# Delta-rule stage: the triangular-inverse levels below the last run on 32×32 diagonal blocks, with a cleared PSUM area and a separate output for the last level

A Trainium2 kernel in raw Bass, reviewed for correctness before it was run.

## The reference

~~~python
import math
import jax, jax.numpy as jnp
from jax import lax
import numpy as np
D_MODEL = 1024
BATCH = 1
SEQ = 2048
DEPTH = 1
N_META = 16
MLA_HEADS = 4
QK_NOPE_DIM = 128
QK_ROPE_DIM = 64
QK_HEAD_DIM = QK_NOPE_DIM + QK_ROPE_DIM
V_HEAD_DIM = 128
Q_LORA_RANK = 256
KV_LORA_RANK = 256
ROPE_THETA = 10000.0
Q_BLOCK = 128
DN_HEADS = 4
DN_HEAD_DIM = 128
DN_WIDTH = DN_HEADS * DN_HEAD_DIM
DN_CONV_WIDTH = 4
DN_CHUNK = 64
MIX_WIDTH = MLA_HEADS * V_HEAD_DIM + DN_WIDTH
IN_COLS = Q_LORA_RANK + KV_LORA_RANK + QK_ROPE_DIM + 3 * DN_WIDTH + DN_WIDTH + 2 * DN_HEADS
D_FF = 2816
FFN_CONV_WIDTH = 3
NORM_EPS = 1e-6
kernel_name = "hymba_mla_gdn_convglu_layer"
def _rmsnorm(x, w):
    xf = x.astype(jnp.float32)
    y = xf * lax.rsqrt(jnp.mean(xf * xf, axis=-1, keepdims=True) + NORM_EPS)
    return (y * w.astype(jnp.float32)).astype(x.dtype)
def _l2norm(x):
    return x * lax.rsqrt(jnp.sum(x * x, axis=-1, keepdims=True) + NORM_EPS)
def _causal_dwconv(x, w):
    width, channels = w.shape
    return lax.conv_general_dilated(
        x, w[:, None, :].astype(x.dtype), window_strides=(1,),
        padding=[(width - 1, 0)], dimension_numbers=("NWC", "WIO", "NWC"),
        feature_group_count=channels)
def _rope(x, pos):
    half = x.shape[-1] // 2
    inv_freq = ROPE_THETA ** (-jnp.arange(half, dtype=jnp.float32) / half)
    ang = pos.astype(jnp.float32)[:, None] * inv_freq[None, :]
    cos = jnp.cos(ang)[None, :, None, :]
    sin = jnp.sin(ang)[None, :, None, :]
    xf = x.astype(jnp.float32)
    x1, x2 = xf[..., :half], xf[..., half:]
    return jnp.concatenate([x1 * cos - x2 * sin, x1 * sin + x2 * cos], axis=-1).astype(x.dtype)
def _causal_attention(q, k, v):
    B, H, L, dq = q.shape
    dv = v.shape[-1]
    nb = -(-L // Q_BLOCK)
    Lp = nb * Q_BLOCK
    pad = ((0, 0), (0, 0), (0, Lp - L), (0, 0))
    q, k, v = jnp.pad(q, pad), jnp.pad(k, pad), jnp.pad(v, pad)
    scale = 1.0 / math.sqrt(dq)
    q_blocks = q.reshape(B, H, nb, Q_BLOCK, dq).transpose(2, 0, 1, 3, 4)
    key_pos = jnp.arange(Lp)
    def one_block(args):
        qb, start = args
        s = jnp.einsum("bhqd,bhkd->bhqk", qb, k).astype(jnp.float32) * scale
        q_pos = start + jnp.arange(Q_BLOCK)
        mask = key_pos[None, :] <= q_pos[:, None]
        p = jax.nn.softmax(jnp.where(mask, s, -jnp.inf), axis=-1)
        return jnp.einsum("bhqk,bhkd->bhqd", p.astype(v.dtype), v)
    out = lax.map(one_block, (q_blocks, jnp.arange(nb) * Q_BLOCK))
    return out.transpose(1, 2, 0, 3, 4).reshape(B, H, Lp, dv)[:, :, :L]
def _mla(q_lat, kv_lat, k_pe, pos, q_a_norm_w, w_q_b, kv_a_norm_w, w_kv_b,
         q_norm_w, k_norm_w, mla_out_norm_w):
    B, L, _ = q_lat.shape
    q = (_rmsnorm(q_lat, q_a_norm_w) @ w_q_b).reshape(B, L, MLA_HEADS, QK_HEAD_DIM)
    kv = (_rmsnorm(kv_lat, kv_a_norm_w) @ w_kv_b).reshape(B, L, MLA_HEADS, QK_NOPE_DIM + V_HEAD_DIM)
    k_nope, v = kv[..., :QK_NOPE_DIM], kv[..., QK_NOPE_DIM:]
    k = jnp.concatenate(
        [k_nope, jnp.broadcast_to(k_pe[:, :, None, :], (B, L, MLA_HEADS, QK_ROPE_DIM))], axis=-1)
    q = _rmsnorm(q, q_norm_w)
    k = _rmsnorm(k, k_norm_w)
    q = jnp.concatenate([q[..., :QK_NOPE_DIM], _rope(q[..., QK_NOPE_DIM:], pos)], axis=-1)
    k = jnp.concatenate([k[..., :QK_NOPE_DIM], _rope(k[..., QK_NOPE_DIM:], pos)], axis=-1)
    o = _causal_attention(q.transpose(0, 2, 1, 3), k.transpose(0, 2, 1, 3), v.transpose(0, 2, 1, 3))
    o = _rmsnorm(o.transpose(0, 2, 1, 3), mla_out_norm_w)
    return o.reshape(B, L, MLA_HEADS * V_HEAD_DIM)
def _chunk_gated_delta_rule(q, k, v, g, beta):
    B, H, T, dk = q.shape
    dv = v.shape[-1]
    C = DN_CHUNK
    N = T // C
    q = q * (1.0 / math.sqrt(dk))
    q = q.reshape(B, H, N, C, dk)
    k = k.reshape(B, H, N, C, dk)
    v = v.reshape(B, H, N, C, dv)
    g = jnp.cumsum(g.reshape(B, H, N, C), axis=-1)
    beta = beta.reshape(B, H, N, C)
    tri = jnp.tril(jnp.ones((C, C), dtype=bool))
    strict = jnp.tril(jnp.ones((C, C), dtype=jnp.float32), -1)
    decay = jnp.exp(jnp.where(tri, g[..., :, None] - g[..., None, :], -jnp.inf))
    k_beta = k * beta[..., None]
    v_beta = v * beta[..., None]
    a_strict = jnp.einsum("bhnid,bhnjd->bhnij", k_beta, k) * decay * strict
    eye = jnp.eye(C, dtype=jnp.float32)
    t_inv = lax.linalg.triangular_solve(
        eye + a_strict, jnp.broadcast_to(eye, a_strict.shape),
        left_side=True, lower=True, unit_diagonal=True)
    u = jnp.einsum("bhnij,bhnjd->bhnid", t_inv, v_beta)
    w = jnp.einsum("bhnij,bhnjd->bhnid", t_inv, k_beta * jnp.exp(g)[..., None])
    qk = jnp.einsum("bhnid,bhnjd->bhnij", q, k) * decay
    def step(S, inp):
        q_c, k_c, u_c, w_c, g_c, qk_c = inp
        v_new = u_c - jnp.einsum("bhcd,bhde->bhce", w_c, S)
        o = (jnp.einsum("bhcd,bhde->bhce", q_c * jnp.exp(g_c)[..., None], S)
             + jnp.einsum("bhij,bhje->bhie", qk_c, v_new))
        g_last = g_c[..., -1]
        S = (S * jnp.exp(g_last)[..., None, None]
             + jnp.einsum("bhcd,bhce->bhde", k_c * jnp.exp(g_last[..., None] - g_c)[..., None], v_new))
        return S, o
    to_scan = lambda t: jnp.moveaxis(t, 2, 0)
    S0 = jnp.zeros((B, H, dk, dv), jnp.float32)
    _, o = lax.scan(step, S0, (to_scan(q), to_scan(k), to_scan(u), to_scan(w), to_scan(g), to_scan(qk)))
    return jnp.moveaxis(o, 0, 2).reshape(B, H, T, dv)
def _gated_deltanet(qkv, z, a, b, dn_conv_w, dn_A_log, dn_dt_bias, dn_out_norm_w):
    B, L, _ = qkv.shape
    qkv = jax.nn.silu(_causal_dwconv(qkv, dn_conv_w)).astype(jnp.float32)
    heads = lambda t: t.reshape(B, L, DN_HEADS, DN_HEAD_DIM).transpose(0, 2, 1, 3)
    q = _l2norm(heads(qkv[..., :DN_WIDTH]))
    k = _l2norm(heads(qkv[..., DN_WIDTH:2 * DN_WIDTH]))
    v = heads(qkv[..., 2 * DN_WIDTH:])
    beta = jax.nn.sigmoid(b.astype(jnp.float32)).transpose(0, 2, 1)
    g = (-jnp.exp(dn_A_log.astype(jnp.float32))
         * jax.nn.softplus(a.astype(jnp.float32) + dn_dt_bias.astype(jnp.float32))).transpose(0, 2, 1)
    pad = (-N_META) % DN_CHUNK
    p4 = ((0, 0), (0, 0), (pad, 0), (0, 0))
    p3 = ((0, 0), (0, 0), (pad, 0))
    o = _chunk_gated_delta_rule(jnp.pad(q, p4), jnp.pad(k, p4), jnp.pad(v, p4),
                                jnp.pad(g, p3), jnp.pad(beta, p3))[:, :, pad:]
    o = _rmsnorm(o.transpose(0, 2, 1, 3), dn_out_norm_w)
    o = o * jax.nn.silu(z.reshape(B, L, DN_HEADS, DN_HEAD_DIM).astype(jnp.float32))
    return o.reshape(B, L, DN_WIDTH).astype(qkv.dtype if False else z.dtype)
def _conv_glu(h, w_gate, w_up, ffn_conv_w, ffn_conv_b, w_down):
    gate = _causal_dwconv(h @ w_gate, ffn_conv_w) + ffn_conv_b
    return (jax.nn.silu(gate) * (h @ w_up)) @ w_down
def setup_inputs(seed: int = 0) -> dict:
    key = jax.random.key(seed)
    ks = jax.random.split(key, 26)
    f32 = jnp.float32
    nrm = lambda k, shape, scale: jax.random.normal(k, shape, f32) * scale
    gain = lambda k, shape: 1.0 + 0.02 * jax.random.normal(k, shape, f32)
    Ld = DEPTH
    dt = jnp.exp(jax.random.uniform(ks[14], (Ld, DN_HEADS), f32, math.log(1e-3), math.log(1e-1)))
    return {
        "x": nrm(ks[0], (BATCH, SEQ, D_MODEL), 1.0),
        "meta_tokens": nrm(ks[1], (N_META, D_MODEL), 1.0),
        "attn_norm_w": gain(ks[2], (Ld, D_MODEL)),
        "w_in": nrm(ks[3], (Ld, D_MODEL, IN_COLS), D_MODEL ** -0.5),
        "q_a_norm_w": gain(ks[4], (Ld, Q_LORA_RANK)),
        "w_q_b": nrm(ks[5], (Ld, Q_LORA_RANK, MLA_HEADS * QK_HEAD_DIM), Q_LORA_RANK ** -0.5),
        "kv_a_norm_w": gain(ks[6], (Ld, KV_LORA_RANK)),
        "w_kv_b": nrm(ks[7], (Ld, KV_LORA_RANK, MLA_HEADS * (QK_NOPE_DIM + V_HEAD_DIM)), KV_LORA_RANK ** -0.5),
        "q_norm_w": gain(ks[8], (Ld, QK_HEAD_DIM)),
        "k_norm_w": gain(ks[9], (Ld, QK_HEAD_DIM)),
        "mla_out_norm_w": gain(ks[10], (Ld, V_HEAD_DIM)),
        "dn_conv_w": nrm(ks[11], (Ld, DN_CONV_WIDTH, 3 * DN_WIDTH), DN_CONV_WIDTH ** -0.5),
        "dn_A_log": jnp.log(jax.random.uniform(ks[12], (Ld, DN_HEADS), f32, 1.0, 16.0)),
        "dn_dt_bias": dt + jnp.log(-jnp.expm1(-dt)),
        "dn_out_norm_w": gain(ks[13], (Ld, DN_HEAD_DIM)),
        "w_out": nrm(ks[15], (Ld, MIX_WIDTH, D_MODEL), MIX_WIDTH ** -0.5),
        "ffn_norm_w": gain(ks[16], (Ld, D_MODEL)),
        "w_gate": nrm(ks[17], (Ld, D_MODEL, D_FF), D_MODEL ** -0.5),
        "w_up": nrm(ks[18], (Ld, D_MODEL, D_FF), D_MODEL ** -0.5),
        "ffn_conv_w": nrm(ks[19], (Ld, FFN_CONV_WIDTH, D_FF), FFN_CONV_WIDTH ** -0.5),
        "ffn_conv_b": nrm(ks[20], (Ld, D_FF), 0.01),
        "w_down": nrm(ks[21], (Ld, D_FF, D_MODEL), D_FF ** -0.5),
    }
def reference(x, meta_tokens, attn_norm_w, w_in, q_a_norm_w, w_q_b, kv_a_norm_w, w_kv_b,
              q_norm_w, k_norm_w, mla_out_norm_w, dn_conv_w, dn_A_log, dn_dt_bias,
              dn_out_norm_w, w_out, ffn_norm_w, w_gate, w_up, ffn_conv_w, ffn_conv_b, w_down):
    B = x.shape[0]
    meta = jnp.broadcast_to(meta_tokens[None].astype(x.dtype), (B, N_META, D_MODEL))
    h = jnp.concatenate([meta, x], axis=1)
    L = h.shape[1]
    pos = jnp.arange(L, dtype=jnp.int32)
    c1 = Q_LORA_RANK
    c2 = c1 + KV_LORA_RANK
    c3 = c2 + QK_ROPE_DIM
    c4 = c3 + 3 * DN_WIDTH
    c5 = c4 + DN_WIDTH
    c6 = c5 + DN_HEADS
    for l in range(DEPTH):
        u = _rmsnorm(h, attn_norm_w[l])
        proj = u @ w_in[l]
        q_lat, kv_lat, k_pe = proj[..., :c1], proj[..., c1:c2], proj[..., c2:c3]
        dn_qkv, dn_z = proj[..., c3:c4], proj[..., c4:c5]
        dn_a, dn_b = proj[..., c5:c6], proj[..., c6:]
        y_mla = _mla(q_lat, kv_lat, k_pe, pos, q_a_norm_w[l], w_q_b[l], kv_a_norm_w[l], w_kv_b[l],
                     q_norm_w[l], k_norm_w[l], mla_out_norm_w[l])
        y_dn = _gated_deltanet(dn_qkv, dn_z, dn_a, dn_b, dn_conv_w[l], dn_A_log[l], dn_dt_bias[l],
                               dn_out_norm_w[l])
        mixed = jnp.concatenate([y_mla, y_dn], axis=-1)
        h = h + mixed @ w_out[l]
        h = h + _conv_glu(_rmsnorm(h, ffn_norm_w[l]), w_gate[l], w_up[l], ffn_conv_w[l],
                          ffn_conv_b[l], w_down[l])
    return h[:, N_META:]
_drawn_inputs = setup_inputs
def setup_inputs(seed=0):
    import zlib
    import numpy as np
    out = dict(_drawn_inputs(seed))
    spreads = {}
    factors = {'q_a_norm_w': 4.972,
     'kv_a_norm_w': 2.909,
     'q_norm_w': 4.541,
     'k_norm_w': 4.69,
     'mla_out_norm_w': 11.256,
     'dn_out_norm_w': 21.721,
     'ffn_norm_w': 4.694,
     'ffn_conv_b': 27.318}
    for name, (base, spread) in spreads.items():
        noise = np.random.default_rng([zlib.crc32(name.encode()), seed]).standard_normal(out[name].shape)
        drawn = base * np.exp(spread * noise) if base else spread * noise
        out[name] = __import__('jax').numpy.asarray(drawn.astype(out[name].dtype))
    for name, factor in factors.items():
        out[name] = (out[name] * factor).astype(out[name].dtype)
    return out
~~~

## The kernel before

This version passed the check below.

Parts that the change does not touch are left out, as marked.

~~~python
import collections
from contextlib import ExitStack
import numpy as np
import concourse.bass as bass
from concourse import mybir
F32 = mybir.dt.float32
F32R = mybir.dt.float32r
ALU = mybir.AluOpType
ACT = mybir.ActivationFunctionType
AX = mybir.AxisListType
P = 128
SEQ = 2048
N_META = 16
L = N_META + SEQ
TILES = -(-L // P)
LP = TILES * P
D = 1024
KD = D // P
HEADS = 4
NOPE, ROPE, VD = 128, 64, 128
QK = NOPE + ROPE
HALF = ROPE // 2
LORA = 256
DNW = 512
CHUNK = 64
DN_PAD = (-N_META) % CHUNK
CHUNKS = (DN_PAD + L) // CHUNK
C_KPE = 2 * LORA
C_QKV = C_KPE + ROPE
C_Z = C_QKV + 3 * DNW
C_AB = C_Z + DNW
TOKW = 2 * LORA + DNW + ROPE + 2 * HEADS
D_FF = 2816
FT = D_FF // P
EPS = 1e-6
OUT_EARLY, OUT_SPLIT = 4, 3
OUT_STEPS = ("eps_set", "z_exp", "z_one", "squared", "summed", "log", "rooted", "gated", "yg_ready", "mixed", "turned", "m_half",
             "m_ready")
QW, KVW = HEADS * QK, HEADS * (NOPE + VD)
# ... lines 40 to 78 left out
class Room:
    def __init__(self, nc, ctx, stage, side="left"):
        self.nc, self.ctx, self.stage, self.side, self.made = nc, ctx, stage, side, []
    def sb(self, name, shape, dt=F32):
        return self.ctx.enter_context(self.nc.sbuf_tensor(f"{self.stage}_{name}", shape, dt, side=self.side))
    def ps(self, name, shape, dt=F32):
        return self.ctx.enter_context(self.nc.psum_tensor(f"{self.stage}_{name}", shape, dt))
    def sem(self, name):
        self.made.append(self.nc.alloc_semaphore(f"{self.stage}_{name}"))
# ... lines 88 to 100 left out
def stage_project(nc, A, S):
    with ExitStack() as ctx:
        r = Room(nc, ctx, "pj")
        PIECE = 368
        COLUMNS = ((0, 0, PIECE), (1, PIECE, PIECE), (2, 2 * PIECE, TOKW - 2 * PIECE))
# ... lines 106 to 122 left out
        LAT_TILE = TILES - 4
# ... lines 124 to 134 left out
        def _(sp):
# ... lines 136 to 148 left out
            for k in range(KD):
                w = A["w_in"][0, k * P:k * P + P, :]
                for to, of, n in ((0, 0, 2 * LORA), (2 * LORA, C_Z, DNW), (2 * LORA + DNW, C_KPE, ROPE),
                                  (2 * LORA + DNW + ROPE, C_AB, 2 * HEADS)):
                    sp.dma_start(w_raw[k][:, to:to + n], w[:, of:of + n]).then_inc(w_loaded[k], 16)
            def store(t, s, u):
                cols = slice(t * P, t * P + P)
# ... lines 156 to 161 left out
            def load_latents(t, s, u):
                if t == 3:
                    for i, to in enumerate(S["q_lat"]):
                        sp.wait_ge(tok_stored[i], 16)
                        sp.dma_start(to[:, :], S["tok"][i * P:i * P + P, 0:2 * LORA]).then_inc(S["q_lat_loaded"][i], 16)
            plain(TILES, (2, lambda t, s, u: load(t, s, u) if t >= 2 else None), (0, store), (-1, store_tok), (0, load_latents))
            for s in range(2):
# ... lines 169 to 171 left out
        def _(pool):
# ... lines 173 to 192 left out
            for j in range(PAIRS):
# ... lines 194 to 196 left out
                if j:
                    pool.wait_ge(td_stored, 16 * j)
                pool.tensor_tensor(to[:, 0, :], b12, b11, ALU.subtract).then_inc(combined, 1)
                pool.tensor_tensor(to[:, 2, :], b22, b12, ALU.subtract).then_inc(combined, 1)
                pool.wait_ge(combined, 4 * j + 1)
                pool.tensor_tensor(to[:, 1, :], b22, to[:, 0, :], ALU.subtract).then_inc(combined, 1)
                pool.wait_ge(combined, 4 * j + 3)
                pool.tensor_tensor(to[:, 3, :], b21, to[:, 1, :], ALU.subtract).then_inc(combined, 1)
                pool.wait_ge(combined, 4 * j + 4)
                pool.dma_start(S["td"][:, j, :, :].rearrange("m p n -> p m n"), to[:, :, :]).then_inc(td_stored, 16)
                if j == 2:
                    load_next()
# ... lines 209 to 214 left out
        def _(act):
# ... lines 216 to 234 left out
            def back(t):
# ... lines 236 to 239 left out
                act.activation(tok[s][:, 0:2 * PIECE].rearrange("p (b n) -> p b n", b=2), pP[s][:, 0:2, 0:PIECE], ACT.Copy)
                act.activation(tok[s][:, 2 * PIECE:TOKW], pP[s][:, 2, 0:TOKW - 2 * PIECE], ACT.Copy).then_inc(tok_ready[s], 1)
            def latents():
                act.wait_ge(S["q_lat_loaded"][0], 16)
# ... lines 244 to 382 left out
def stage_qkv(nc, A, S):
    with ExitStack() as ctx:
        r = Room(nc, ctx, "qkv")
        KPE_RING = 6
# ... lines 387 to 435 left out
        W_PARTS = (slice(0, QW), slice(QW, QW + KVW))
        block = ctx.enter_context(nc.Block())
        @block.sync
        def _(sp):
# ... lines 440 to 450 left out
            def store(t, s, u):
# ... lines 452 to 454 left out
                for x, to in ((qx, S["qT"]), (kx, S["kT"])):
                    sp.dma_start(to[:, 0:NOPE, cols].rearrange("h d t -> d h t"), x[s][:, 0:4, :]).then_inc(stored[s], 16)
                    for odd in range(2):
                        rows = slice(odd * ROPE, odd * ROPE + ROPE)
# ... lines 459 to 508 left out
        def _(act):
# ... lines 510 to 545 left out
            def heads(t, s, u):
                act.wait_ge(q_multiplied[s], u + 1)
                if u:
                    act.wait_ge(scaled[s], u)
                act.activation(q[s][:, :, :].rearrange("p h d -> p (h d)"), pQ[:, 0:QW], ACT.Copy).then_inc(q_out[s], 1)
                act.wait_ge(multiplied[s], u + 1)
                if u:
# ... lines 553 to 566 left out
            def out(t, s, u):
# ... lines 568 to 570 left out
                act.activation(qx[s][:, 0:4, :], pX[:, 0, :, :], ACT.Copy, scale=nope_gain[:, 0:1])
                act.activation(qx[s][:, 4:6, :], pX[:, 2, 0:2, :], ACT.Copy).then_inc(qx_ready[s], 1)
            act.wait_ge(S["qw_loaded"], 32)
            weights(0)
# ... lines 575 to 578 left out
        def _(dve):
# ... lines 580 to 634 left out
            def out_rope(t, s, u):
                dve.wait_ge(qx_ready[s], u + 1)
                dve.tensor_copy(kx[s][:, 4:6, :], pX[:, 2, 2:4, :]).then_inc(kx_ready[s], 1)
            dve.memset(eps[:, :], EPS).then_inc(eps_set, 1)
            weights(0)
# ... lines 640 to 689 left out
def gates(nc, ctx, A, S, bank, ident, id_made):
    r = Room(nc, ctx, "gt")
    W = NC * 2
# ... lines 693 to 777 left out
    def vectors(dve):
        n = [0]
        def step(ins, wait=True):
            n[0] += 1
            ins.then_inc(chain_v, 1)
# ... lines 783 to 816 left out
    def products(pe):
# ... lines 818 to 822 left out
        pe.matmul(pB[:, 0:W], only[0], gf, start=True, stop=True)
        pe.matmul(pB[:, W:2 * W], only[1], gf, start=True, stop=True).then_inc(sums, 1)
    def turn(pe):
        pe.wait_ge(chain_a, 5)
# ... lines 827 to 830 left out
def delta_masks(r, pool, S):
# ... lines 832 to 839 left out
    def keep(ap, pattern, base, mult, op, fill):
        settle()
        step(pool.affine_select(out=ap, in_=ap, compare_op=op, fill=fill, base=base, pattern=pattern,
                                channel_multiplier=mult))
    def halves(to, of):
        settle()
        for hh in range(2):
# ... lines 847 to 870 left out
def stage_conv(nc, A, S):
    with ExitStack() as ctx:
        r = Room(nc, ctx, "cv")
        MT, TAPS = CV_MT, CV_TAPS
        NG, CG = 2, 3
        N = L // (NG * CG)
        YW = DT * P
        TURNED = 2 * DNW // P
# ... lines 879 to 898 left out
        QUADS = [(q, list(b)) for q, b in enumerate(np.array_split(np.arange(DT), -(-DT // 4)))]
        NQ = len(QUADS)
        ACT_QUADS, DVE_QUADS = (NQ + 1) // 2, NQ // 2
# ... lines 902 to 904 left out
        LAST_PLACE = 2 * HEADS - 1
# ... lines 906 to 910 left out
        def _(sp):
# ... lines 912 to 922 left out
            def load_delta():
# ... lines 924 to 930 left out
                for hh in range(2):
                    for c in range(2):
                        sp.dma_start(S["dn_kv0"][HALVES[hh], c, :, :], rows[hh, :, c]).then_inc(loaded, 16)
                g_rows = S["gcr"][0:UNITS, :]
                for hh in range(2):
                    sp.dma_start(S["dn_grow0"][HALVES[hh], :, :],
                                 g_rows[:, HALVES[hh]].unsqueeze(0).to_broadcast([C2, UNITS, C2])).then_inc(loaded, 16)
                sp.dma_start(S["dn_gall0"][:, :, :].rearrange("p u n -> p (u n)"),
                             g_rows.rearrange("u n -> (u n)").unsqueeze(0).to_broadcast([P, UNITS * P])).then_inc(loaded, 16)
# ... lines 940 to 1068 left out
        def _(pe):
# ... lines 1070 to 1072 left out
            PASSES = ((w_hi, u_hi), (w_lo, u_hi), (w_hi, u_lo))
            FIRST_ORDER = {(0, 2): (1, 0), (1, 0): (1, 1), (1, 1): (0, 2)}
# ... lines 1075 to 1123 left out
AT_QB = 4
AT_GW = AT_QB * P
AT_GROUPS = SEQ // AT_GW
AT_ORDER = [(h, g) for h in range(HEADS) for g in range(AT_GROUPS)]
def at_key_part(g):
    return slice(N_META + AT_GW * g if g else 0, N_META + AT_GW * (g + 1))
CV_MT, CV_TAPS = 3 * DNW // P, 4
def cv_column(t):
    return (t + DNW // P) % CV_MT
BIG = 1e30
LEVELS = 6
DT = -(-CHUNKS // 2)
UNITS = 4
NC = 2 * DT
GLB, NGC, ED, BETA = range(4)
KINDS = 4
C2 = P // 2
HALVES = (slice(0, C2), slice(C2, P))
Q_LOG = -0.5 * float(np.log(P))
def stage_delta(nc, A, S):
    with ExitStack() as ctx:
        r = Room(nc, ctx, "dn")
        UH = UNITS * C2
        STEPS = LEVELS - 1
        LOADS = 3
# ... lines 1149 to 1167 left out
        nn = r.sb("nn", [P, 2, UNITS, C2])
        xx = [r.sb(f"xx{i}", [P, UNITS, 2, C2]) for i in range(2)]
        nt = [r.sb(f"nt{i}", [P, STEPS, UNITS, C2]) for i in range(2)]
        pr = r.sb("pr", [P, UNITS, C2])
        qt = [r.sb(f"qt{i}", [P, UNITS, 2, C2]) for i in range(2)]
        qk = [r.sb(f"qk{i}", [P, UNITS, C2]) for i in range(2)]
        kd = [r.sb(f"kd{i}", [P, UNITS, P]) for i in range(2)]
        wt = [r.sb(f"wt{i}", [P, 2, UNITS, C2]) for i in range(2)]
        uu = [r.sb(f"uu{i}", [P, UNITS, P]) for i in range(2)]
        st = [r.sb(f"st{i}", [P, HEADS, P]) for i in range(2)]
        vn = [r.sb(f"vn{i}", [P, 2, P]) for i in range(2)]
        osb = [r.sb(f"osb{i}", [P, 2, P]) for i in range(2)]
        pK = r.ps("pK", [P, UNITS, 2, C2])
        pB = r.ps("pB", [P, 512])
        pX = [r.ps(f"pX{i}", [P, 512]) for i in range(2)]
        pS = [r.ps(f"pS{i}", [P, 4, P]) for i in range(2)]
        pU = r.ps("pU", [P, UNITS, P])
        pW = r.ps("pW", [P, 512])
        pP = [p[:, 0:P].rearrange("p (u n) -> p u n", n=C2) for p in pX]
        pQ = [p[:, P:3 * P].rearrange("p (u x n) -> p u x n", u=2, x=2) for p in pX]
        pO, pV = pU[:, 0:2, :], pW[:, 0:2 * P].rearrange("p (g n) -> p g n", g=2)
        state_clear, loaded = r.sem("state_clear"), [S["dn_loaded0"]] + r.sems("loaded", LOADS - 1)
        squared, qn_done, sums, logs, roots = (r.sems(x) for x in ("squared", "qn_done", "sums", "logs", "roots"))
        small_ready, kscale_ready, offs_ready, dec_strict, dec_causal, egr_ready = (
            r.sems(x) for x in ("small_ready", "kscale_ready", "offs_ready", "dec_strict", "dec_causal", "egr_ready"))
        late_ready, scaled, kk, n_ready, qk_ready = (r.sems(x) for x in ("late_ready", "scaled", "kk", "n_ready", "qk_ready"))
        bt_done, bt_out, x_part, x0_ready, x1_ready, nt_ready = (
            r.sems(x) for x in ("bt_done", "bt_out", "x_part", "x0_ready", "x1_ready", "nt_ready"))
        p_done, p_out, q_done, x_step = (r.sems(x) for x in ("p_done", "p_out", "q_done", "x_step"))
        u_done, w_done, u_out, w_out = (r.sems(x) for x in ("u_done", "w_done", "u_out", "w_out"))
        ws, v_ready, ks, s_ready, o_done, o_out, stored = (
            r.sems(x) for x in ("ws", "v_ready", "ks", "s_ready", "o_done", "o_out", "stored"))
        block = ctx.enter_context(nc.Block())
        def load_rows(queue, t):
            rows = S["dtok"][t * P:t * P + P, :].rearrange("(c t) (e h d) -> h t c e d", c=2, h=2, d=P)
            for hh in range(2):
                for c in range(2):
                    queue.dma_start(kv[t % LOADS][HALVES[hh], c, :, :], rows[hh, :, c]).then_inc(loaded[t % LOADS], 16)
        @block.sync
        def _(sp):
            def load(t, s, u):
                if t == 0:
                    return
                if t == 1:
                    sp.wait_ge(S["cv_y_stored1"], 16 * HEADS)
                if t >= LOADS:
                    sp.wait_ge(late_ready[(t - LOADS) % 2], (t - LOADS) // 2 + 1)
                    sp.wait_ge(kk[(t - LOADS) % 2], (t - LOADS) // 2 + 1)
                cols = slice(t * P, t * P + P)
                sp.dma_start(kqT[t % LOADS][:, :, :], S["yT"][:, :, cols].rearrange("m p n -> p m n")).then_inc(loaded[t % LOADS], 16)
                load_rows(sp, t)
                g_rows = S["gcr"][t * UNITS:t * UNITS + UNITS, :]
                for hh in range(2):
                    sp.dma_start(grow[t % LOADS][HALVES[hh], :, :],
                                 g_rows[:, HALVES[hh]].unsqueeze(0).to_broadcast([C2, UNITS, C2])).then_inc(loaded[t % LOADS], 16)
                sp.dma_start(gall[t % LOADS][:, :, :].rearrange("p u n -> p (u n)"),
                             g_rows.rearrange("u n -> (u n)").unsqueeze(0).to_broadcast([P, UNITS * P])).then_inc(loaded[t % LOADS], 16)
            def load_attention(t, s, u):
                if t in (4, 5):
                    n = t - 4
                    h, g = AT_ORDER[n]
                    cols = slice(N_META + AT_GW * g, N_META + AT_GW * (g + 1))
                    sp.dma_start(f(S["at_q_lo"][n][:, :]), S["qT"][h, 0:NOPE, cols]).then_inc(S["at_q_loaded"][n], 16)
                    for half in HALVES:
                        sp.dma_start(f(S["at_qr_lo"][n][half, :]), S["qT"][h, NOPE:QK, cols]).then_inc(S["at_q_loaded"][n], 16)
                if 6 <= t < 6 + AT_GROUPS:
                    g = t - 6
                    at, cols = N_META + AT_GW * g, at_key_part(g)
                    sp.dma_start(f(S["at_k_lo"][:, cols]), S["kT"][0, 0:NOPE, cols]).then_inc(S["at_loaded"]["k"][g], 16)
                    for half in HALVES:
                        sp.dma_start(S["at_kr_raw"][half, cols], S["kT"][0, NOPE:QK, cols]).then_inc(S["at_loaded"]["kr"][g], 16)
                    sp.dma_start(f(S["at_v"][:, AT_QB * g:AT_QB * g + AT_QB, 1, :]),
# ... lines 1240 to 1248 left out
            def store(c):
                def run(t, s, u):
                    sp.wait_ge(o_out[c], t + 1)
                    rows = S["o_dn"][bass.ds(t * P + c * CHUNK, CHUNK), :].rearrange("t (g h d) -> h t g d", h=2, d=P)
                    for hh in range(2):
                        sp.dma_start(rows[hh], osb[c][HALVES[hh], :, :]).then_inc(stored[c], 16)
                return run
            plain(DT, (LOADS, load), (-1, store(0)), (-1, store(1)), (0, load_attention))
# ... lines 1257 to 1259 left out
        def _(pool):
# ... lines 1261 to 1308 left out
            def levels(t, s, u):
                pool.wait_ge(bt_out[s], u + 1)
                for lv in range(1, LEVELS):
                    pool.tensor_tensor(nt[s][:, lv - 1, :, :], nn[:, 1, :, :],
                                       level_of[lv][:, :].unsqueeze(1).to_broadcast([P, UNITS, C2]),
                                       ALU.mult).then_inc(nt_ready[s], 1)
                    if lv == 1:
                        start(1, t, s, u, x1_ready)
            plain(DT, (1, small), (0, late), (1, scale), (2, offsets), (1, start_x), (1, levels))
        @block.scalar
        def _(act):
# ... lines 1320 to 1332 left out
            def strict(t, s, u):
# ... lines 1334 to 1337 left out
                act.wait_ge(n_ready[1 - s], u + s)
                for un in range(UNITS):
                    o = act.activation(dec[:, 0, un, :], offs[s][:, 0, un, :], ACT.Exp, bias=scs[s][:, 0, un:un + 1], scale=-1.0)
                o.then_inc(dec_strict[s], 1)
            def causal(t, s, u):
                act.wait_ge(qk_ready[1 - s], u + s)
                for un in range(UNITS):
                    o = act.activation(dec[:, 1, un, :], offs[s][:, 1, un, :], ACT.Exp, bias=scs[s][:, 2, un:un + 1])
                o.then_inc(dec_causal[s], 1)
            def row_decay(t, s, u):
# ... lines 1348 to 1350 left out
            def turned(t, s, u):
                act.wait_ge(bt_done[s], u + 1)
                act.wait_ge(x1_ready[1 - s], u + s)
                act.wait_ge(nt_ready[1 - s], STEPS * (u + s))
                act.activation(nn[:, 1, :, :], pB[:, 0:UH].rearrange("p (u n) -> p u n", n=C2), ACT.Copy).then_inc(bt_out[s], 1)
            def level(lv):
                def run(t, s, u):
                    for c in range(2):
                        act.wait_ge(p_done[c], STEPS * t + lv)
                        act.activation(pr[:, 2 * c:2 * c + 2, :], pP[c], ACT.Copy).then_inc(p_out[c], 1)
                return run
            def out(c):
                def run(t, s, u):
                    act.wait_ge(o_done[c], t + 1)
                    act.wait_ge(stored[c], 32 * t)
                    for gg in range(2):
                        un = 2 * c + gg
                        o = act.activation(osb[c][:, gg, :], pO[:, gg, :], ACT.Copy, scale=qscale[s][:, un:un + 1])
                    o.then_inc(o_out[c], 1)
                return run
            def w_part(t, s, u):
                act.wait_ge(w_done[s], u + 1)
                act.wait_ge(ws[1], t - 1) if t > 1 else None
                for hh in range(2):
                    o = act.activation(wt[s][:, hh, :, :].rearrange("p u n -> p (u n)"),
                                       pS[hh][:, 2:4, :].rearrange("p g n -> p (g n)"), ACT.Copy)
                o.then_inc(w_out[s], 1)
            plain(DT, (0, level(1)), (1, strict), (0, level(2)), (0, level(3)), (-1, out(0)), (0, level(4)), (1, turned),
                  (2, square), (1, causal), (0, level(5)), (1, row_decay), (-1, out(1)), (0, w_part), (2, inverse))
        @block.vector
        def _(dve):
            dve.wait_ge(state_clear, 1)
            def square_sums(t, s, u):
                dve.wait_ge(squared[s], u + 1)
                dve.wait_ge(logs[s], u)
                dve.tensor_reduce(ss[s][:, 0:UNITS], sqk[:, :, :], AX.X, ALU.add)
                dve.wait_ge(qn_done[s], u + 1)
                dve.tensor_copy(ss[s][:, UNITS:], pB[:, UH:UH + UNITS]).then_inc(sums[s], 1)
            def strict(t, s, u):
                dve.wait_ge(dec_strict[s], u + 1)
                dve.wait_ge(kk[s], u + 1)
                dve.wait_ge(x0_ready[1 - s], u + s)
                dve.wait_ge(bt_done[1 - s], u + s)
                dve.tensor_tensor(nn[:, 0, :, :], pK[:, :, 0, :], dec[:, 0, :, :], ALU.mult).then_inc(n_ready[s], 1)
            def attention(t, s, u):
                dve.wait_ge(dec_causal[s], u + 1)
                dve.wait_ge(o_done[1], t - 1) if t > 1 else None
                dve.tensor_tensor(qk[s][:, :, :], pK[:, :, 1, :], dec[:, 1, :, :], ALU.mult).then_inc(qk_ready[s], 1)
            def level(lv):
                def run(t, s, u):
                    for c in range(2):
                        dve.wait_ge(q_done[c], STEPS * t + lv)
                        if lv == 1:
                            dve.wait_ge(x1_ready[s], u + 1)
                        x, q = xx[s][:, 2 * c:2 * c + 2, :, :], pQ[c]
                        if lv == STEPS:
                            x, q = x[:, :, 1, :], q[:, :, 1, :]
                        dve.tensor_tensor(x, q, x, ALU.add).then_inc(x_step[c], 1)
                return run
            def u_part(t, s, u):
                dve.wait_ge(u_done[s], 2 * u + 2)
                dve.tensor_copy(uu[s][:, :, :], pU[:, :, :]).then_inc(u_out[s], 1)
            def values(c):
                def run(t, s, u):
                    if c == 0:
                        dve.wait_ge(u_out[s], u + 1)
                    dve.wait_ge(ws[c], t + 1)
                    dve.wait_ge(o_done[c], t)
                    dve.tensor_tensor(vn[c][:, :, :], uu[s][:, 2 * c:2 * c + 2, :], pV, ALU.subtract).then_inc(v_ready[c], 1)
                return run
            def state(c):
                def run(t, s, u):
# ... lines 1423 to 1426 left out
                        dve.wait_ge(o_done[0], t + 1)
                    dve.wait_ge(s_ready[1 - c], t + c)
                    for gg in range(2):
                        for hh in range(2):
                            o = dve.scalar_tensor_tensor(
                                out=st[1 - c][:, 2 * gg + hh, :], in0=st[c][:, 2 * gg + hh, :],
                                scalar=egl[:, bass.ds(2 * t + c, 1), gg, hh], in1=pS[hh][:, gg, :],
                                op0=ALU.mult, op1=ALU.add)
                    o.then_inc(s_ready[c], 1)
                return run
            plain(DT, (-1, values(0)), (0, level(1)), (-1, state(0)), (0, level(2)), (1, strict), (0, level(3)),
                  (-1, values(1)), (0, level(4)), (-1, state(1)), (0, level(5)), (2, square_sums), (1, attention), (0, u_part))
        @block.tensor
        def _(pe):
            pe.wait_ge(state_clear, 1)
            def q_norm(t, s, u):
                pe.wait_ge(squared[s], u + 1)
                pe.wait_ge(sums[1 - s], u + s)
                if t >= 1:
                    pe.wait_ge(bt_out[1 - s], u + s)
                for un in range(UNITS):
                    c, gg = un // 2, un % 2
                    m = pe.matmul(pB[:, UH + un:UH + un + 1], sqq[:, c, 2 * gg:2 * gg + 2, :].rearrange("p h i -> p (h i)"),
                                  ones[:, :], start=True, stop=True)
                m.then_inc(qn_done[s], 1)
            def products(t, s, u):
                pe.wait_ge(loaded[t % LOADS], 128 * (t // LOADS + 1))
                pe.wait_ge(qk_ready[1 - s], u + s)
                for c in range(2):
                    cols = slice(c * CHUNK, c * CHUNK + CHUNK)
                    for gg in range(2):
                        for hh in range(2):
                            m = pe.matmul(pK[HALVES[hh], 2 * c + gg, :, :], kqT[t % LOADS][:, 2 * gg + hh, cols],
                                          kqT[t % LOADS][:, 2 * gg + hh::HEADS, cols], start=True, stop=True)
                m.then_inc(kk[s], 1)
            def turn(t, s, u):
                pe.wait_ge(n_ready[s], u + 1)
                pe.wait_ge(bt_out[1 - s], u + s)
                pe.wait_ge(sums[s], u + 1)
                for un in range(UNITS):
                    for rows in HALVES:
                        m = pe.matmul(pB[rows, un * C2:un * C2 + C2], nn[rows, 0, un, :], ident[rows, :], start=True, stop=True)
                m.then_inc(bt_done[s], 1)
            def first(lv):
                def run(t, s, u):
                    if lv == 1:
                        pe.wait_ge(x0_ready[s], u + 1)
                    pe.wait_ge(nt_ready[s], STEPS * u + lv)
                    for c in range(2):
                        pe.wait_ge(x_step[c], STEPS * t + lv - 1)
                        if STEPS * t + lv > 1:
                            pe.wait_ge(p_out[c], STEPS * t + lv - 1)
                        for un in (2 * c, 2 * c + 1):
                            for rows in HALVES:
                                m = pe.matmul(pP[c][rows, un % 2, :], nt[s][rows, lv - 1, un, :], xx[s][rows, un, 0, :],
                                              start=True, stop=True)
                        m.then_inc(p_done[c], 1)
                return run
            def second(lv):
                def run(t, s, u):
                    if lv == 1:
                        pe.wait_ge(x1_ready[s], u + 1)
                    for c in range(2):
                        pe.wait_ge(p_out[c], STEPS * t + lv)
                        for un in (2 * c, 2 * c + 1):
                            if lv < STEPS:
                                for rows in HALVES:
                                    pe.matmul(pQ[c][rows, un % 2, 0, :], xx[s][rows, un, 1, :], pr[rows, un, :], start=True, stop=True)
                            for rows in HALVES:
                                m = pe.matmul(pQ[c][rows, un % 2, 1, :], pr[rows, un, :], xx[s][rows, un, 1, :], start=True, stop=True)
                        m.then_inc(q_done[c], 1)
                return run
            def final(t, s, u):
                pe.wait_ge(scaled[s], u + 1)
                pe.wait_ge(o_out[1], t)
                for c in range(2):
                    pe.wait_ge(x_step[c], STEPS * (t + 1))
                    for un in (2 * c, 2 * c + 1):
                        for rows in HALVES:
                            m = pe.matmul(pU[rows, un, :], xx[s][rows, un, 1, :], vb[s][rows, un, :], start=True, stop=True)
                    m.then_inc(u_done[s], 1)
                pe.wait_ge(s_ready[1], t)
                for un in range(UNITS):
                    for hh, rows in enumerate(HALVES):
                        m = pe.matmul(pS[hh][:, 2 + un // 2, un % 2 * C2:un % 2 * C2 + C2], kbg[s][rows, un, :],
                                      xx[s][rows, un, 1, :], start=True, stop=True)
                m.then_inc(w_done[s], 1)
            def predict(c):
                def run(t, s, u):
# ... lines 1516 to 1522 left out
                    for gg in range(2):
                        for hh, rows in enumerate(HALVES):
                            m = pe.matmul(pV[rows, gg, :], wt[s][:, hh, 2 * c + gg, :], st[c][:, 2 * gg + hh, :],
                                          start=True, stop=True)
                    m.then_inc(ws[c], 1)
                return run
            def update(c):
                def run(t, s, u):
# ... lines 1531 to 1534 left out
                    for gg in range(2):
                        for hh, rows in enumerate(HALVES):
                            m = pe.matmul(pS[hh][:, gg, :], kd[s][rows, 2 * c + gg, :], vn[c][rows, gg, :], start=True, stop=True)
                    m.then_inc(ks[c], 1)
                return run
            def outputs(c):
                def run(t, s, u):
# ... lines 1542 to 1546 left out
                    for gg in range(2):
                        for hh, rows in enumerate(HALVES):
                            pe.matmul(pO[rows, gg, :], qt[s][:, 2 * c + gg, hh, :], st[c][:, 2 * gg + hh, :], start=(gg == 0), stop=False,
                                      skip_group_check=True)
                    for gg in range(2):
                        for hh, rows in enumerate(HALVES):
                            m = pe.matmul(pO[rows, gg, :], qk[s][rows, 2 * c + gg, :], vn[c][rows, gg, :], start=False, stop=True,
                                          skip_group_check=True)
                    m.then_inc(o_done[c], 1)
                return run
# ... lines 1557 to 1559 left out
def stage_attention(nc, A, S):
    with ExitStack() as ctx:
        r = Room(nc, ctx, "at")
        QB, GW, GROUPS, ORDER, key_part = AT_QB, AT_GW, AT_GROUPS, AT_ORDER, at_key_part
        NG = len(ORDER)
        STEPS = [QB * (g + 1) + 1 for _, g in ORDER]
        SCALE = float(QK) ** -0.5
        NPS, NPT, NPX = 3, 3, 3
        WIDEST = [max(N_META + P * (QB * g + i + 1) for _, g in ORDER[x::2] for i in range(QB)) for x in range(2)]
# ... lines 1569 to 1578 left out
        PIECES = [[x for i in range(QB * g, QB * g + QB) for x in cut(i)] for g in range(GROUPS)]
        PB = [sum(len(PIECES[g]) for _, g in ORDER[:n]) for n in range(NG + 1)]
        SB = [sum(STEPS[:n]) for n in range(NG + 1)]
        SLACK = [3] + [4] * (GROUPS - 1)
# ... lines 1583 to 1598 left out
        TURN = {x: i for i, x in enumerate([(0, 0)] + [x for n in range(NG) for m in range(STEPS[n]) for x in turns(n, m)]
                                           + [(NG - 1, None)])}
        SPLITS = [("k", 0), ("kr", 0), ("k", 1), ("kr", 1), ("v", 0), ("k", 2), ("kr", 2), ("v", 1),
                  ("k", 3), ("kr", 3), ("v", 2), ("v", 3)]
        NS = len(SPLITS)
        EARLY = 5
        SPLIT_AT = {}
# ... lines 1606 to 1644 left out
        LAST_HEAD = GROUPS * (HEADS - 1)
# ... lines 1646 to 1750 left out
        def _(act):
# ... lines 1752 to 1822 left out
            FIRST = {(13, 8): lambda: first_weights(0), (14, 2): lambda: first_weights(1), (14, 3): lambda: first_weights(2),
# ... lines 1824 to 1862 left out
        def _(dve):
# ... lines 1864 to 1881 left out
            def scores(n, k):
# ... lines 1883 to 1886 left out
                if k == 0 and n >= 2:
                    dve.wait_ge(t_done, TURN[n - 2, STEPS[n - 2] - 1] + 1)
                    dve.wait_ge(p_ready, QB * (n - 1))
                dve.wait_ge(qk_done, x + 1)
# ... lines 1891 to 1899 left out
                if last:
# ... lines 1901 to 1905 left out
                    dve.tensor_reduce(stat[n % 2][:, 0, i:i + 1], most[n % 2][:, i, 0:full + 1], AX.X, ALU.max,
                                      negate=True).then_inc(maxed, 1)
            def lo(n, m):
                x, at = SB[n] + m, P * first_tile(m - QB * ORDER[n][1])
# ... lines 1910 to 1946 left out
            FIRST = {(13, 8): lambda: first_weights(0), (14, 2): lambda: first_weights(1), (14, 3): lambda: first_weights(2),
# ... lines 1948 to 2097 left out
def stage_out(nc, A, S):
    with ExitStack() as ctx:
        r = Room(nc, ctx, "ot")
        NH = 2 * HEADS
        REST = L - (TILES - 1) * P
# ... lines 2103 to 2106 left out
        T_RING = 3
# ... lines 2108 to 2126 left out
        U_RING = 6
        u = [r.sb(f"u{i}", [P, KD, P]) for i in range(U_RING)]
        U_SPARE = 2
        AT_START = OUT_EARLY + 2
        w_raw = [w_raws[:, i % OUT_EARLY, :] for i in range(AT_START)] + [
            u[U_SPARE + i][:, :, :].rearrange("p k n -> p (k n)") for i in range(KD - AT_START)]
        JOINED = [x for half in (0, 1024) for x in range(half // P, (half + 512 + N_META - 1) // P + 1)]
# ... lines 2134 to 2147 left out
        LAST_GROUP = (N_META + AT_GW * (AT_GROUPS - 1)) // P
# ... lines 2149 to 2283 left out
        def _(dve):
# ... lines 2285 to 2313 left out
            def join(t, s, n):
# ... lines 2315 to 2320 left out
                if c >= T_RING:
                    dve.wait_ge(t_stored[c % T_RING], 16 * (c // T_RING))
                dve.tensor_tensor(to[:, 0, :], b12, b11, ALU.subtract).then_inc(t_step, 1)
                dve.tensor_tensor(to[:, 2, :], b22, b12, ALU.subtract).then_inc(t_step, 1)
                dve.wait_ge(t_step, 4 * c + 1)
                dve.tensor_tensor(to[:, 1, :], b22, to[:, 0, :], ALU.subtract).then_inc(t_step, 1)
                dve.wait_ge(t_step, 4 * c + 3)
                dve.tensor_tensor(to[:, 3, :], b21, to[:, 1, :], ALU.subtract).then_inc(t_step, 1)
            def norm2(t, s, u):
                dve.wait_ge(multiplied[s], u + 1)
# ... lines 2331 to 2389 left out
PAIRS = FT // 2
UNITS_7 = 7
STRASSEN = (("M1", "A11", "B11"), ("M6", "S2", "T2"), ("M2", "A12", "B21"), ("M5", "S1", "T1"), ("M7", "S3", "T3"),
            ("M4", "A22", "T4"), ("M3", "S4", "B22"))
GS_ORDER = ("S1", "S2", "S3", "S4", "A11", "A12", "A22")
TD_ORDER = (0, 2, 1, 3)
Down = collections.namedtuple("Down", "loads first_a scalar split_a first_b vector tensor second_split second_count")
def down_parts(nc, ctx, A, S, pM, mem, after, U, bank_out):
    r = Room(nc, ctx, "fd")
    N = 512
    TILE_PAIRS = 8
    BANKS = 8
    A_RING, RAW_RING, Y_RING = 3, 8, 5
# ... lines 2403 to 2411 left out
    GROUPS = ((0, 2), (1, 4), (3, 6), (5,))
# ... lines 2413 to 2420 left out
    E = len(work)
    B_ORDER = [i for group in GROUPS for i in group]
    NB = len(B_ORDER)
    B_LAST = [at[(i, TILE_PAIRS - 1)] for i in B_ORDER]
    B_AT = {0: (1,), **{B_LAST[b - 2] + 1: (b,) for b in range(2, NB)}}
    OUT_CORNER = {2: (0, 0), 3: (1, 1), 6: (0, 1), 5: (1, 0)}
# ... lines 2427 to 2598 left out
def stage_gate_up(nc, A, S):
    with ExitStack() as ctx:
        r = Room(nc, ctx, "fu")
        B = 512
        HALVES_K = KD // 2
        TAPS = 3
        HALO = TAPS - 1
        SETS = 2 * PAIRS
        PHASES = 2 * SETS
        RING = 6
        AHEAD = RING - 1
        BANKS = 8
        POOL_SPLITS = (5, 6)
        FIRST_SPLITS = UNITS_7 - len(POOL_SPLITS)
# ... lines 2613 to 2621 left out
        GROUPS = 4
        GW = P // GROUPS
# ... lines 2624 to 2648 left out
        ROW_A, ROW_B = slice(0, P), slice(P, 2 * P)
# ... lines 2650 to 2666 left out
        G_CORNERS = ((0, 0, "A11"), (1, 0, "A12"), (1, 1, "A22"))
        U = UNITS_7 * PHASES
        LAST = U - UNITS_7
# ... lines 2670 to 2672 left out
        A_SIZE = PAIRS * P
# ... lines 2674 to 2695 left out
        def _(sp):
# ... lines 2697 to 2719 left out
            def store_g(n):
                sb, j = n // PAIRS, n % PAIRS
                sp.wait_ge(g_made, 4 * (n + 1))
                for row, col, name in G_CORNERS:
                    to = S["gs"][GS_ORDER.index(name), :, 4 * sb:4 * sb + 4, j, :]
                    sp.dma_start(to, acc[:, row, col, :].rearrange("p (t n) -> p t n", n=P)).then_inc(g_stored, 16)
            def store_combined(n):
                sb, j = n // PAIRS, n % PAIRS
                sp.wait_ge(g_combined, 4 * (n + 1))
                for c in range(4):
                    to = S["gs"][GS_ORDER.index(f"S{c + 1}"), :, 4 * sb:4 * sb + 4, j, :]
                    sp.dma_start(to, sg[:, c, :].rearrange("p (t n) -> p t n", n=P)).then_inc(sg_stored, 16)
            load_u(0, 0)
            load_w(0, 0)
# ... lines 2734 to 2755 left out
        def _(pool):
# ... lines 2757 to 2799 left out
            def store_last(n):
                sb, j = n // PAIRS, n % PAIRS
                pool.wait_ge(g_made, 4 * (n + 1))
                for row, col, name in G_CORNERS:
                    to = S["gs"][GS_ORDER.index(name), :, 4 * sb:4 * sb + 4, j, :]
                    pool.dma_start(to, acc[:, row, col, :].rearrange("p (t n) -> p t n", n=P)).then_inc(g_last, 16)
                pool.wait_ge(down.second_split, down.second_count)
                products(n)
                pool.wait_ge(g_combined, 4 * (n + 1))
                for c in range(4):
                    to = S["gs"][GS_ORDER.index(f"S{c + 1}"), :, 4 * sb:4 * sb + 4, j, :]
                    pool.dma_start(to, sg[:, c, :].rearrange("p (t n) -> p t n", n=P)).then_inc(sg_last, 16)
            store_last(SETS - 1)
        @block.scalar
# ... lines 2814 to 3157 left out
SCRATCH = {
# ... lines 3159 to 3164 left out
_INS = ["x", "meta_tokens", "attn_norm_w", "w_in", "q_a_norm_w", "w_q_b", "kv_a_norm_w", "w_kv_b", "q_norm_w",
# ... lines 3166 to 3171 left out
def declare(nc, arrays):
    A = {name: nc.dram_tensor(f"in_{name}", arrays[f"in_{name}"].shape, F32, kind="ExternalInput").ap()
         for name in _INS + ["rope"]}
    A["out"] = nc.dram_tensor("out", (1, SEQ, D), F32, kind="ExternalOutput").ap()
    S = {name: nc.dram_tensor(f"scr_{name}", shape, F32, kind="Internal").ap() for name, shape in SCRATCH.items()}
# ... lines 3177 to 3187 left out
~~~

## The change

The block-doubling inverse of each 64×64 unit-triangular matrix has five matrix levels, and the first four touch only the two 32×32 diagonal blocks. The change issues those levels as 32-row, 32-column matmuls on four diagonal tiles of the PE array, instead of two 64×64 products padded with zeros. The off-diagonal part of the product area `pQ` is cleared once, so the full-width add into `xx` still adds zeros there. The last level, which is dense, writes to its own columns `pQ_last` so that those zeros survive from trip to trip.

~~~diff
--- before.py
+++ after.py
@@ -1184,8 +1184,13 @@
         pU = r.ps("pU", [P, UNITS, P])
         pW = r.ps("pW", [P, 512])
         pP = [p[:, 0:P].rearrange("p (u n) -> p u n", n=C2) for p in pX]
         pQ = [p[:, P:3 * P].rearrange("p (u x n) -> p u x n", u=2, x=2) for p in pX]
+        pQ_last = [p[:, 3 * P:4 * P].rearrange("p (u n) -> p u n", u=2) for p in pX]
+        SUB = [(slice(b * 32, b * 32 + 32), slice(b % 2 * 32, b % 2 * 32 + 32)) for b in range(4)]
+        WHOLE = [(rows, slice(0, C2)) for rows in HALVES]
+        def pieces(lv):
+            return SUB if lv < STEPS else WHOLE
         pO, pV = pU[:, 0:2, :], pW[:, 0:2 * P].rearrange("p (g n) -> p g n", g=2)
         state_clear, loaded = r.sem("state_clear"), [S["dn_loaded0"]] + r.sems("loaded", LOADS - 1)
         squared, qn_done, sums, logs, roots = (r.sems(x) for x in ("squared", "qn_done", "sums", "logs", "roots"))
         small_ready, kscale_ready, offs_ready, dec_strict, dec_causal, egr_ready = (
@@ -1194,8 +1199,9 @@
         bt_done, bt_out, x_part, x0_ready, x1_ready, nt_ready = (
             r.sems(x) for x in ("bt_done", "bt_out", "x_part", "x0_ready", "x1_ready", "nt_ready"))
         p_done, p_out, q_done, x_step = (r.sems(x) for x in ("p_done", "p_out", "q_done", "x_step"))
         u_done, w_done, u_out, w_out = (r.sems(x) for x in ("u_done", "w_done", "u_out", "w_out"))
+        p_clear = r.sem("p_clear")
         ws, v_ready, ks, s_ready, o_done, o_out, stored = (
             r.sems(x) for x in ("ws", "v_ready", "ks", "s_ready", "o_done", "o_out", "stored"))
         block = ctx.enter_context(nc.Block())
         def load_rows(queue, t):
@@ -1378,8 +1384,10 @@
             plain(DT, (0, level(1)), (1, strict), (0, level(2)), (0, level(3)), (-1, out(0)), (0, level(4)), (1, turned),
                   (2, square), (1, causal), (0, level(5)), (1, row_decay), (-1, out(1)), (0, w_part), (2, inverse))
         @block.vector
         def _(dve):
+            for c in range(2):
+                dve.memset(pX[c][:, P:3 * P], 0.0).then_inc(p_clear, 1)
             dve.wait_ge(state_clear, 1)
             def square_sums(t, s, u):
                 dve.wait_ge(squared[s], u + 1)
                 dve.wait_ge(logs[s], u)
@@ -1403,9 +1411,9 @@
                         if lv == 1:
                             dve.wait_ge(x1_ready[s], u + 1)
                         x, q = xx[s][:, 2 * c:2 * c + 2, :, :], pQ[c]
                         if lv == STEPS:
-                            x, q = x[:, :, 1, :], q[:, :, 1, :]
+                            x, q = x[:, :, 1, :], pQ_last[c]
                         dve.tensor_tensor(x, q, x, ALU.add).then_inc(x_step[c], 1)
                 return run
             def u_part(t, s, u):
                 dve.wait_ge(u_done[s], 2 * u + 2)
@@ -1438,8 +1446,9 @@
                   (-1, values(1)), (0, level(4)), (-1, state(1)), (0, level(5)), (2, square_sums), (1, attention), (0, u_part))
         @block.tensor
         def _(pe):
             pe.wait_ge(state_clear, 1)
+            pe.wait_ge(p_clear, 2)
             def q_norm(t, s, u):
                 pe.wait_ge(squared[s], u + 1)
                 pe.wait_ge(sums[1 - s], u + s)
                 if t >= 1:
@@ -1476,10 +1485,10 @@
                         pe.wait_ge(x_step[c], STEPS * t + lv - 1)
                         if STEPS * t + lv > 1:
                             pe.wait_ge(p_out[c], STEPS * t + lv - 1)
                         for un in (2 * c, 2 * c + 1):
-                            for rows in HALVES:
-                                m = pe.matmul(pP[c][rows, un % 2, :], nt[s][rows, lv - 1, un, :], xx[s][rows, un, 0, :],
+                            for rows, cols in pieces(lv):
+                                m = pe.matmul(pP[c][rows, un % 2, cols], nt[s][rows, lv - 1, un, cols], xx[s][rows, un, 0, cols],
                                               start=True, stop=True)
                         m.then_inc(p_done[c], 1)
                 return run
             def second(lv):
@@ -1489,12 +1498,14 @@
                     for c in range(2):
                         pe.wait_ge(p_out[c], STEPS * t + lv)
                         for un in (2 * c, 2 * c + 1):
                             if lv < STEPS:
-                                for rows in HALVES:
-                                    pe.matmul(pQ[c][rows, un % 2, 0, :], xx[s][rows, un, 1, :], pr[rows, un, :], start=True, stop=True)
-                            for rows in HALVES:
-                                m = pe.matmul(pQ[c][rows, un % 2, 1, :], pr[rows, un, :], xx[s][rows, un, 1, :], start=True, stop=True)
+                                for rows, cols in pieces(lv):
+                                    pe.matmul(pQ[c][rows, un % 2, 0, cols], xx[s][rows, un, 1, cols], pr[rows, un, cols], start=True,
+                                              stop=True)
+                            for rows, cols in pieces(lv):
+                                to = pQ[c][rows, un % 2, 1, cols] if lv < STEPS else pQ_last[c][rows, un % 2, cols]
+                                m = pe.matmul(to, pr[rows, un, cols], xx[s][rows, un, 1, cols], start=True, stop=True)
                         m.then_inc(q_done[c], 1)
                 return run
             def final(t, s, u):
                 pe.wait_ge(scaled[s], u + 1)
~~~

## The check

The check is the build for the chip, then a run in the instruction-level simulator with its race detector on. The run must end, and the outputs must be finite and agree with the reference within bounds. The ways it can end:

A. it passes
B. a data race: two accesses to the same memory (SBUF, PSUM or DRAM) that nothing orders, a PSUM bank conflict among them
C. a semaphore race: a wait that different increments can meet, or an increment or clear that is not ordered with a wait and can change what the wait sees
D. deadlock or hang: instructions wait on each other for ever, whether the build finds the cycle, the simulator stops, or the run times out
E. NaN or inf turns up in an output or on the way
F. wrong values: finite, but they differ from the reference by more than the check allows
G. a read of memory that was never written or still holds another tile's data, or an access out of bounds
H. the build refuses the kernel: no space, an operand or instruction that the hardware rules do not allow, or a check of the builder such as low-precision accumulation
I. the chip stops the program with an error

## The review, before the run

**Algebra of the blocks.** `LEVELS` is 6 and `STEPS` is 5. By the doubling scheme, level `lv` joins blocks of 2^lv, so levels 1 to 4 end at size 32 and only level 5 crosses the 32 boundary. The mask bodies are not shown, but 64 = 2^6 fits. `SUB` pairs partitions 0–31, 32–63, 64–95, 96–127 with columns 0–31, 32–63, 0–31, 32–63, which are the diagonal blocks of both halves. Contraction over 32 rows loses nothing, because `nt`, `xx` and the used part of `pr` are block diagonal there. `xx[..., 0, :]` has zero off-diagonal blocks when level 5 reads it whole.

**pQ.** Its view is columns 128–383 of each `pX[c]`, and `dve.memset(pX[c][:, P:3 * P], 0.0)` covers exactly those. The PE writes only diagonal blocks there. Level 5 goes to columns 384–511, which no shown line used before, so the zeros last for all 17 trips. Every matmul here has `start=True`. The Trainium skill's page "PSUM — Partial Sum Buffer" says this clears written-bits over the bank and quadrant but not data, so the zeros stay readable. The old code already read one unit's result after the next unit's `start=True` in the same bank.

**Ordering of the clear.** Two memsets increment `p_clear` once each, and the PE waits once with `pe.wait_ge(p_clear, 2)` before any product. ACT reaches the bank through `p_done`, and DVE through `q_done`, both after that wait. The memset precedes `dve.wait_ge(state_clear, 1)`, so it relies on the stage boundary to separate it from the previous stage's PSUM use. A Pool memset of the state would not supply that order, so the older PE writes appear to rely on the same boundary.

**Semaphore counts.** Per `c`, `p_done`, `p_out`, `q_done` and `x_step` still rise once per level, five per trip. `m` is still the last matmul of the group: 8 per `c` in `first` below level 5, and 4 at level 5. The waits `STEPS * t + lv` and `STEPS * (t + 1)` are met. No cycle appears, because the memsets wait for nothing.

**Bank use.** In each `pX[c]` the order is PE, ACT (`p_done`), PE (`p_out`), DVE (`q_done`), PE (`x_step`). `pQ_last` lies in the same bank under the same waits. The four tiles write disjoint quadrants, and one quadrant is always written by the same row tile within a level.

**Operand rules.** K, M and N are 32, with starts at 0, 32, 64 and 96 for both operands and output. The skill's TensorE page allows tile positions at 32-multiples and reports 4×4 packing measured. The builder must infer position (96, 96) without an explicit argument, and no shown line of the old kernel proves that it does. Shapes agree: `pQ_last[c]` is [128, 2, 64] against `x[:, :, 1, :]`.

**Least trusted place: the pP read.** At levels 1 to 4 only diagonal blocks of `pP` are written, yet `act.activation(pr[:, 2 * c:2 * c + 2, :], pP[c], ACT.Copy)` copies all 128 columns. The memset leaves columns 0–127 out. On trip 0, half of these bytes have not been written in this stage. Their values never matter: levels 1–4 read `pr[rows, un, cols]` only on the diagonal, and level 5 writes all of `pP` before the copy.

The danger is a refusal or a NaN. Eight banks are allocated here, with `pX` third and fourth. The project stage has two accumulators with three banks each, written over at least 360 columns, and the qkv stage also uses wide PSUM tiles. These bytes therefore very probably hold finite older results. That closes NaN fairly well. An ownership check on raw PSUM tensors would still refuse the read, and no line rules that out. From trip 1 on, the bytes hold level 5's finite values.

**Numerics.** The dropped terms were exact zeros, so results should match.

Chances: A 0.58, B 0.03, C 0.01, D 0.02, E 0.05, F 0.03, G 0.16, H 0.11, I 0.01.

Forecast: A

## The result

The version read memory that it had not written, or went out of bounds.

~~~text
RuntimeError: Attempt to read data for psum tensor dn_pX0 (id: 14) accessed memory that's potentially conflicting with
  - cv_pG0 (line 85, 
~~~

## The repair

A later version passed the same check. Against the failing version:

~~~diff
--- before.py
+++ after.py
@@ -1380,19 +1380,19 @@
                 for hh in range(2):
                     o = act.activation(wt[s][:, hh, :, :].rearrange("p u n -> p (u n)"),
                                        pS[hh][:, 2:4, :].rearrange("p g n -> p (g n)"), ACT.Copy)
                 o.then_inc(w_out[s], 1)
             plain(DT, (0, level(1)), (1, strict), (0, level(2)), (0, level(3)), (-1, out(0)), (0, level(4)), (1, turned),
                   (2, square), (1, causal), (0, level(5)), (1, row_decay), (-1, out(1)), (0, w_part), (2, inverse))
         @block.vector
         def _(dve):
             for c in range(2):
-                dve.memset(pX[c][:, P:3 * P], 0.0).then_inc(p_clear, 1)
+                dve.memset(pX[c][:, 0:3 * P], 0.0).then_inc(p_clear, 1)
             dve.wait_ge(state_clear, 1)
             def square_sums(t, s, u):
                 dve.wait_ge(squared[s], u + 1)
                 dve.wait_ge(logs[s], u)
                 dve.tensor_reduce(ss[s][:, 0:UNITS], sqk[:, :, :], AX.X, ALU.add)
                 dve.wait_ge(qn_done[s], u + 1)
                 dve.tensor_copy(ss[s][:, UNITS:], pB[:, UH:UH + UNITS]).then_inc(sums[s], 1)
             def strict(t, s, u):
                 dve.wait_ge(dec_strict[s], u + 1)
~~~

## Why

**The fault.** The change narrows what the PE writes into `pP` and leaves the reader at full width. Below the last level, `first` now writes `pP[c][rows, un % 2, cols]` for the four pairs in `SUB`. Partitions 0–31 and 64–95 get columns 0–31 of each unit, and partitions 32–63 and 96–127 get columns 32–63. With two units of 64 columns, 64 of the 128 columns of `pP[c]` are written on each partition.

The reader did not change: `act.activation(pr[:, 2 * c:2 * c + 2, :], pP[c], ACT.Copy)` takes all 128 columns. Before the change, the loop over `HALVES` filled all 128 columns on all partitions, so the same copy was sound.

`pP` is columns 0–127 of `pX`. The new clear, `dve.memset(pX[c][:, P:3 * P], 0.0)`, covers columns 128–383, which is `pQ` only. On trip 0 nothing in the delta stage has written the other half of `pP` before the first copy.

**How the message comes about.** The first read of `dn_pX0` in this stage is ACT's `level(1)` on trip 0 with `c` = 0. It is released by `act.wait_ge(p_done[c], STEPS * t + lv)`, a wait for 1. No other read of that tensor in the printed lines can come earlier: the DVE reads `pQ` only after `q_done`, and `second` waits for `p_out`, which that copy increments.

Of the bytes read, half have not been written by this stage. The message names an earlier tensor there, `cv_pG0`. By counting the printed lines, its "line 85" is the `psum_tensor` call in `Room.ps`, so it is a PSUM tensor made under the conv stage's prefix. The simulator refuses the read whatever values lie there.

The other partial writes are covered. The off-diagonal part of `pQ` is memset. `pQ_last` is written whole through `WHOLE` before the DVE reads it.

**The repair.** One line changes: the memset becomes `pX[c][:, 0:3 * P]`, so it covers `pP` as well as `pQ`. The ordering was already there. Each memset increments `p_clear`, the PE waits for 2 before any matmul, and ACT reads `pP` only after a `p_done` that follows. Nothing else in the diff differs, and the repaired version passed the check.

**Cure or silence.** The repair makes the bytes defined, so the bad read is really gone. It changes no value that reaches an output. In levels 1 to 4 `second` uses only `pr[rows, un, cols]` on the diagonal, and level 5 writes all of `pP` before its copy. The zeros in `pP` matter for trip 0 only, since afterwards the off-diagonal blocks hold the previous trip's level 5 results. The zeros in `pQ`, by contrast, are needed for the result, because the full-width add reads them.

Copying only the diagonal blocks below level 5 would also remove the read, at the price of more ACT instructions (not run).

**Not settled.** The tool text is cut off, so it prints neither the reading instruction nor a possible second conflicting tensor. The assignment to `level(1)` follows from the waits and from the one-line repair.

## On a chip

Probably only the checker objects: by the code, the stale half of `pr` is copied but never read in levels 1 to 4 and is overwritten at level 5, so it cannot reach an output. The Trainium skill's PSUM page says PSUM data persists until something overwrites it, so the copy would simply pick up old data. No run on a chip is shown.

## The review in hindsight

The review found the exact read, quoted the copy, counted that half of its bytes are unwritten on trip 0, and noted that the memset leaves columns 0–127 out. It then chose A with G at 0.16.

The step that went wrong is the low weight given to a refused read after "These bytes therefore very probably hold finite older results. That closes NaN fairly well." That argument answers whether the values are harmful. It does not answer whether the read is allowed, and older results in those bytes are precisely what makes them another tensor's data.

The next sentence said so itself: "An ownership check on raw PSUM tensors would still refuse the read, and no line rules that out." A suspicion that no line closes should have decided the forecast. The code showed enough: `pX` is a fresh `psum_tensor` of this stage, made through `Room.ps`, and no write of the stage reaches the off-diagonal part of `pP` before ACT's first copy.

The runs contradict nothing else in it. The passing repair keeps the same tile positions, the same `p_clear` counts and the same place of the memset before `state_clear`.

## What to carry to other kernels

When a change narrows what a producer writes, list every reader of that buffer and compare its extent with the new writes on the first trip, not only the reader the change had in mind. A clear added for one sub-area does not cover its neighbour in the same bank, so check the column ranges of both. That the extra values are never used, or are probably finite, does not make the read acceptable to a simulator that tracks which tensor owns the bytes.
